# Two-layer network with RWKV, sparse attention, token mixer and FFN stages

A Trainium2 kernel in Tile, and a series of changes to it. Each change is traced through the code, then its result is given.

`build` keeps the activations in eight feature chunks `self.h`, 272 tokens wide, and runs eight stages over them: four FFNs, `rwkv`, `dsa`, `mixer` and `conv_ffn`. Weights arrive in order as blocks of sixteen 128×128 pieces in tag `raw`; each call of `half` takes eight pieces and splits them into a float32r part `hi` on ScalarE and a remainder `lo` on VectorE or GpSimd. `mm3` adds three products per piece into a PSUM tile; the PSUM tags `mm`, `ax` and `po` have four, three and one slots of one bank each. `sumsq` squares the chunks, sums over features with TensorE, takes the inverse root on GpSimd and spreads it over all partitions through a matmul of `self.ones` with scaled identity columns. Tile derives waits from the tiles that instructions read and write, and hands a slot on when every access to its tile is done.

## The inputs

The reference program's inputs, by name, type and shape:

~~~text
x: float32 [1, 256, 1024]
meta: float32 [16, 1024]
norm_g: float32 [2, 3, 1024]
ffn_w_in: float32 [2, 2, 1024, 5632]
ffn_w_out: float32 [2, 2, 2816, 1024]
rk_mix: float32 [1, 6, 1024]
rk_w_r: float32 [1, 1024, 1024]
rk_w_k: float32 [1, 1024, 1024]
rk_w_v: float32 [1, 1024, 1024]
rk_w_o: float32 [1, 1024, 1024]
rk_w0: float32 [1, 1024]
rk_w1: float32 [1, 1024, 64]
rk_w2: float32 [1, 64, 1024]
rk_a0: float32 [1, 1024]
rk_a1: float32 [1, 1024, 64]
rk_a2: float32 [1, 64, 1024]
rk_g1: float32 [1, 1024, 160]
rk_g2: float32 [1, 160, 1024]
rk_k_k: float32 [1, 1024]
rk_k_a: float32 [1, 1024]
rk_r_k: float32 [1, 16, 64]
rk_lnx_g: float32 [1, 1024]
rk_lnx_b: float32 [1, 1024]
at_w_in: float32 [1, 1024, 2120]
at_q_g: float32 [1, 64]
at_k_g: float32 [1, 64]
at_w_o: float32 [1, 1024, 1024]
attn_norm_w_2: float32 [1, 1024]
w_in_2: float32 [1, 1024, 11824]
ret_norm_w_2: float32 [1, 1024]
w_ret_out_2: float32 [1, 1024, 1024]
sc_conv_w_2: float32 [1, 3, 1024]
w_sc_out_2: float32 [1, 1024, 1024]
nsa_cmp_pos_2: float32 [1, 2, 32, 64]
nsa_cmp_w1_2: float32 [1, 2, 2048, 256]
nsa_cmp_w2_2: float32 [1, 2, 256, 64]
w_nsa_out_2: float32 [1, 1024, 1024]
w_mix_out_2: float32 [1, 1024, 1024]
ffn_norm_w_2: float32 [1, 1024]
w_ffn_up_2: float32 [1, 1024, 5632]
ffn_conv_w_2: float32 [1, 3, 5632]
w_ffn_down_2: float32 [1, 2816, 1024]
final_norm_w_2: float32 [1024]
~~~

## The kernel

This version passes the check below. Parts that the changes do not touch are left out, as marked.

~~~python
import math
from contextlib import ExitStack
import numpy as np
import concourse.bass as bass
import concourse.bacc as bacc
import concourse.tile as tile
from concourse import mybir
F32 = mybir.dt.float32
F32R = mybir.dt.float32r
I32 = mybir.dt.int32
AF = mybir.ActivationFunctionType
OP = mybir.AluOpType
AX = mybir.AxisListType
PSUM = bass.MemoryType.PSUM
D = 1024
T = 272
S = 256
M0 = 16
FF = 2816
KC = 8
NEG = -1e30
CDEC = math.exp(-0.5)
def constants():
# ... lines 24 to 60 left out
    ed = np.concatenate([np.tile(np.eye(64), (1, 2)), np.zeros((64, 128))], 0)
    out["c_dsa"] = np.concatenate([np.tile(c64, (2, 1)), np.tile(s64, (2, 1)), r128, dup, ca, cb, ed], 1).astype(f)
    theta = 10000.0 ** (-np.linspace(0.0, 1.0, 64))
    ang = np.arange(S)[:, None] * theta[None, :]
    cr = np.tile(np.cos(ang).T, (2, 1)); sr = np.tile(np.sin(ang).T, (2, 1))
# ... lines 66 to 84 left out
class Program:
    BT = 16
    HT = 8
    def __init__(self, nc, n_blocks, debug=()):
# ... lines 89 to 93 left out
        dt = lambda n, s, kind="ExternalInput": nc.dram_tensor(n, s, F32, kind=kind).ap()
        self.d_w = dt("wst", (n_blocks, 128, self.BT * 128))
        self.d_x = dt("xt", (128, KC, T))
        self.vec_names = {}
        self.d_vec = dt("vecs", (128, self.n_vecs()))
        self.d_small = dt("rk_small", (128, 5376))
        self.d_cmp1 = dt("cmp_w1", (2, 128, 16 * 256))
        self.d_cmp2 = dt("cmp_w2", (128, 2 * 2 * 64))
        self.d_cpos = dt("cmp_pos", (128, 2 * 16))
        self.d_c = {k: dt(k, v.shape) for k, v in self.consts.items()}
        self.d_out = dt("out_t", (128, KC, S), "ExternalOutput")
        scratch = lambda n, s: nc.dram_tensor(n, s, F32, kind="Internal").ap()
        self.d_blk, self.d_blk4 = scratch("blk", (128, 1024)), scratch("blk4", (16, 256))
        self.d_inv, self.d_inv4 = scratch("inv", (2, 128, 1024)), scratch("inv4", (16, 256))
    VECS = (
        [(f"g{i}{j}", 8) for i in range(2) for j in range(3)] + [(f"mix{i}", 8) for i in range(6)]
        + [(n, 8) for n in ("w0", "a0", "k_k", "k_a", "r_k", "lnx_g", "lnx_b")]
        + [("q_g", 1), ("k_g", 1), ("attn2", 8), ("retn", 8)] + [(f"sc{i}", 8) for i in range(3)]
        + [("ffn2", 8)] + [(f"fc{i}", 44) for i in range(3)] + [("fin", 8)]
    )
    def n_vecs(self):
        n = 0
        for name, c in self.VECS:
            self.vec_names[name] = n
            n += c
        return n
    def v(self, name, c=0, rows=slice(0, 128)):
        i = self.vec_names[name] + c
        return self.vecs[rows, i:i + 1]
    def open_stream(self):
        self.cur = None
        self.pos = 0
        self.turn = self.on_pool = 0
    def half(self, specs):
        nc = self.nc
        n = len(specs)
        assert n <= self.HT
        specs = list(specs) + [None] * (self.HT - n)
        hb = self.BT // self.HT
        if self.pos % hb == 0:
            self.raw = self.p_raw.tile([128, self.BT * 128], F32, name="raw", tag="raw", bufs=self.RAW)
            nc.sync.dma_start(out=self.raw, in_=self.d_w[self.pos // hb])
        o = (self.pos % hb) * self.HT * 128
        self.pos += 1
        self.specs += specs
        w = self.HT * 128
        hi = self.p_spl.tile([128, self.HT, 128], F32R, name="whi", tag="whi", bufs=self.SPL)
        lo = self.p_spl.tile([128, self.HT, 128], F32R, name="wlo", tag="wlo", bufs=self.SPL)
        r = self.raw[:, o:o + w].rearrange("p (k m) -> p k m", m=128)
        nc.scalar.activation(hi[:, :n], r[:, :n], AF.Copy)
        self.turn += self.on_pool
        e = nc.vector
        if self.turn >= 1:
            self.turn -= 1
            e = nc.gpsimd
        e.tensor_sub(lo[:, :n], r[:, :n], hi[:, :n].bitcast(F32))
        return hi, lo
    def mm3(self, p, w, i, x, first, last):
        hi, lo = w
        nc = self.nc
        nc.tensor.matmul(p, hi[:, i], x[0], start=first, stop=False)
        nc.tensor.matmul(p, hi[:, i], x[1], start=False, stop=False)
        nc.tensor.matmul(p, lo[:, i], x[0], start=False, stop=last)
    def ps(self, name="mm"):
        return self.p_ps.tile([128, 512], F32, name="ps_" + name, tag=name, bufs={"mm": 4, "ax": 3, "po": 1}[name])
    def gemm(self, specs, X, N):
        p = self.ps()
        w = self.half(specs)
        for k in range(len(specs)):
            self.mm3(p[:, :N], w, k, X[k], k == 0, k == len(specs) - 1)
        return p[:, :N]
    def col(self, name, lead, m, n=KC, k0=0, cols=None, rows=None):
        cols = cols if cols is not None else (m * 128, 128)
        if rows is not None:
            return [(name, lead, rows[k], cols) for k in range(n)]
        return [(name, lead, ((k0 + k) * 128, 128), cols) for k in range(n)]
    def t(self, shape=None, dt=F32, bufs=None, name="t"):
        shape = shape or [128, T]
        return self.p_tmp.tile(shape, dt, name=name, tag="t", bufs=bufs or self.TMP)
    def lab(self, n):
        pass
    def dump(self, name, ap):
        if name in self.debug:
            shape = tuple(ap.shape)
            d = self.nc.dram_tensor("dbg_" + name, shape, F32, kind="ExternalOutput").ap()
            self.nc.sync.dma_start(out=d, in_=ap)
            self.dumps.append("dbg_" + name)
    def rsqrt(self, ms, y, t):
        v = self.nc.vector
        v.tensor_scalar(t.bitcast(I32), ms.bitcast(I32), 1, None, op0=OP.arith_shift_right)
        v.tensor_scalar(y.bitcast(I32), t.bitcast(I32), -1, 0x5F3759DF, op0=OP.mult, op1=OP.add)
        for _ in range(3):
            v.tensor_mul(t, y, y)
            v.scalar_tensor_tensor(t, t, -0.5, ms, op0=OP.mult, op1=OP.mult)
            v.scalar_tensor_tensor(y, t, 1.5, y, op0=OP.add, op1=OP.mult)
    def split_x(self, hi, lo, src, scale=1.0):
        nc = self.nc
        nc.scalar.activation(hi, src, AF.Copy, scale=scale)
        if isinstance(scale, float) and scale == 1.0:
            nc.vector.tensor_sub(lo, src, hi.bitcast(F32))
        else:
            nc.vector.scalar_tensor_tensor(lo, src, scale, hi.bitcast(F32), op0=OP.mult, op1=OP.subtract)
    def x_tiles(self):
        X = []
        self.xt = []
        for i in range(2):
            hi = self.p_x.tile([128, 4, T], F32R, name=f"xh{i}", tag=f"xh{i}")
            lo = self.p_x.tile([128, 4, T], F32R, name=f"xl{i}", tag=f"xl{i}")
            for c in range(4):
                X.append((hi[:, c], lo[:, c]))
        return X
    def rsqrt_pool(self, ms, y, t):
        g = self.nc.gpsimd
        g.tensor_scalar(y.bitcast(I32), ms.bitcast(I32), -0.5, 1597463007.0, op0=OP.mult, op1=OP.add)
        for _ in range(3):
            g.tensor_mul(t, y, y)
            g.tensor_mul(t, t, ms)
            g.tensor_scalar(t, t, -0.5, 1.5, op0=OP.mult, op1=OP.add)
            g.tensor_mul(y, y, t)
    def sumsq(self, t0, by_pe=False):
        nc = self.nc
        G, PE = nc.gpsimd, nc.tensor
        n = T - t0
        blk = [(o, min(o, n - 128)) for o in range(0, n, 128)]
        nb = len(blk)
        p = self.ps("ax")
        sq = self.t(name="sq")[:, :n]
        for c in range(KC):
            h = self.h[c][:, t0:]
            s2 = sq if c == 0 else self.t(name="s2")[:, :n]
            if by_pe:
                nc.scalar.activation(s2, h, AF.Square)
                for i, (o, u) in enumerate(blk):
                    PE.matmul(p[:, i:i + 1], s2[:, u:u + 128], self.onesd[:, 0:1], start=c == 0 and i == 0, stop=c == KC - 1,
                              skip_group_check=True)
                continue
            G.tensor_mul(s2, h, h)
            if c:
                G.tensor_add(sq, sq, s2)
        if not by_pe:
            for i, (o, u) in enumerate(blk):
                PE.matmul(p[:, i:i + 1], sq[:, u:u + 128], self.onesd[:, 0:1], start=True, stop=True)
        r = [self.p_x.tile([128, 4], F32, name=x, tag=x, bufs=2)[:, :nb] for x in ("rms", "rt", "rtm")]
        nc.scalar.activation(r[0], p[:, :nb], AF.Copy, bias=1e-6)
        self.rsqrt_pool(*r)
        self.rt = r[1]
        p = self.ps("ax")
        for i, (o, u) in enumerate(blk):
            d = self.t([128, 128], name="dg")
            w = min(128, n - o)
            G.tensor_scalar(d[:, :w], self.eye[:, o - u:o - u + w], r[1][:, i:i + 1], None, op0=OP.mult)
            PE.matmul(p[:, o:o + w], self.ones, d[:, :w], start=True, stop=True)
        y = self.p_x.tile([128, T], F32, name="rstd", tag="rstd", bufs=1)[:, :n]
        nc.scalar.activation(y, p[:, :n], AF.Copy)
        return y
    def norm_x(self, g, t0, first=False):
        n = T - t0
        X = [(a[:, :n], b[:, :n]) for a, b in self.x_tiles()]
        for c in range(KC):
            self.split_x(X[c][0], X[c][1], self.h[c][:, t0:], self.v(g, c))
        return X, self.sumsq(t0, first)
    def ffn(self, layer, idx, g, t0=0):
        nc = self.nc
        n = T - t0
        with ExitStack() as es:
            P = es.enter_context(self.tc.tile_pool(name="ffn", bufs=1))
            X, rstd = self.norm_x(g, t0, (layer, idx) == (0, 0))
            H = []
            for j in range(22):
                pg = self.gemm(self.col("ffn_w_in", (layer, idx), j), X, n)
                pu = self.gemm(self.col("ffn_w_in", (layer, idx), 22 + j), X, n)
                gt, st, ut = (self.t(name=x)[:, :n] for x in ("gt", "st", "ut"))
                nc.vector.tensor_mul(gt, pg, rstd)
                nc.scalar.activation(st, gt, AF.Silu)
                nc.vector.tensor_mul(ut, pu, rstd)
                nc.gpsimd.tensor_mul(ut, ut, st)
                hh = P.tile([128, n], F32R, name=f"hh{j}")
                hl = P.tile([128, n], F32R, name=f"hl{j}")
                self.split_x(hh, hl, ut)
                H.append((hh, hl))
            for mp in range(4):
                pp = [self.ps(), self.ps()]
                seq = [(k, mi) for k in range(22) for mi in range(2)]
                for b in range(0, 44, 8):
                    part = seq[b:b + 8]
                    w = self.half([("ffn_w_out", (layer, idx), (k * 128, 128), ((2 * mp + mi) * 128, 128)) for k, mi in part])
                    for i, (k, mi) in enumerate(part):
                        self.mm3(pp[mi][:, :n], w, i, H[k], k == 0, k == 21)
                for mi in range(2):
                    c = 2 * mp + mi
                    nc.vector.scalar_tensor_tensor(self.h[c][:, t0:], pp[mi][:, :n], 0.5, self.h[c][:, t0:],
                                                   op0=OP.mult, op1=OP.add)
    def rwkv(self):
        nc, tc = self.nc, self.tc
        V, A, G, PE = nc.vector, nc.scalar, nc.gpsimd, nc.tensor
        es = ExitStack()
        P0 = es.enter_context(tc.tile_pool(name="rk0", bufs=1))
        half = lambda name: [P0.tile([128, 4, T], F32, name=f"{name}{i}", tag=f"{name}{i}") for i in range(2)]
        sig, aa, kk, kr, rr = (half(x) for x in ("sig", "aa", "kk", "kr", "rr"))
        sg, sgb = P0.tile([128, T], F32, name="sg"), P0.tile([32, T], F32, name="sgb")
        cw = P0.tile([128, 400], F32, name="c_wkv")
        nc.sync.dma_start(out=cw, in_=self.d_c["c_wkv"])
        gmask, reset = cw[:, 0:128], cw[:, 128:400]
        pp = lambda arr, p: arr[p // 4][:, p % 4]
        omx = P0.tile([128, 48], F32, name="omx")
        i0 = self.vec_names["mix0"]
        V.tensor_scalar(omx, self.vecs[:, i0:i0 + 48], -1.0, 1.0, op0=OP.mult, op1=OP.add)
        hn = [P0.tile([128, 320], F32, name=f"hn{c}", tag=f"hv{c}") for c in range(KC)]
        rstd = self.sumsq(0)
        for c in range(KC):
            G.memset(hn[c][:, 0:1], 0.0)
            V.scalar_tensor_tensor(hn[c][:, 1:T + 1], self.h[c], self.v("g01", c), rstd, op0=OP.mult, op1=OP.mult)
        def mixed(i, c):
            x = self.t(name="xm")
            A.activation(x, hn[c][:, 1:T + 1], AF.Copy, scale=omx[:, 8 * i + c:8 * i + c + 1])
            V.scalar_tensor_tensor(x, hn[c][:, :T], self.v(f"mix{i}", c), x, op0=OP.mult, op1=OP.add)
            return x
        def mixed_x(i):
            X = self.x_tiles()
            for c in range(KC):
                self.split_x(X[c][0], X[c][1], mixed(i, c))
            return X
        CS = []
        self.lab("lora")
        with ExitStack() as e1:
            P1 = e1.enter_context(tc.tile_pool(name="rk1", bufs=1))
            sm = P1.tile([128, 3328], F32, name="sm")
            nc.sync.dma_start(out=sm, in_=self.d_small[:, 0:3328])
            w1 = sm[:, 0:512].rearrange("p (k m) -> p k m", m=64)
            a1 = sm[:, 512:1024].rearrange("p (k m) -> p k m", m=64)
# ... lines 324 to 326 left out
            for o, i, w in ((0, 1, w1), (64, 4, a1)):
                for c in range(KC):
                    PE.matmul(pl[o:o + 64, :T], w[:, c], mixed(i, c), start=c == 0, stop=c == KC - 1)
            lo = self.t(name="lora")
            A.activation(lo[0:64], pl[0:64, :T], AF.Tanh)
            A.activation(lo[64:128], pl[64:128, :T], AF.Copy)
            self.lab("xk")
            X = mixed_x(2)
# ... lines 335 to 340 left out
            for hf in range(2):
                cs = P0.tile([128, 4, T], F32, name="cs", tag=f"gg{hf}")
# ... lines 343 to 351 left out
            X = mixed_x(0)
# ... lines 353 to 385 left out
        P2 = es.enter_context(tc.tile_pool(name="rk2", bufs=1))
        CH = [(c * 64, 64) for c in range(4)] + [(256, 16)]
        own = lambda par: slice(64 * par, 64 * par + 64)
        W, LK, PC, N, AR = [], [], [], [], []
        gmb = gmask.rearrange("p (a s) -> p a s", a=2)
        for hf in range(2):
            w = P2.tile([128, 4, 2, 2, T], F32, name=f"W{hf}", tag=f"W{hf}")
            lk = P2.tile([128, 4, 4, 2, 64], F32, name=f"LK{hf}")
            W.append(w); LK.append(lk)
            if hf == 0:
                tm = P2.tile([128, 4, 4, T], F32, name="tm", tag="W1")
                pt, pm, pi = (tm[:, i] for i in range(3))
            else:
                pt, pm, pi = (self.p_x.tile([128, 4, T], F32, name="tm", tag=x) for x in ("xh0", "xh1", "xl0"))
# ... lines 400 to 403 left out
            pc = P2.tile([128, 4, 4], F32, name=f"PC{hf}")
# ... lines 405 to 419 left out
            n = P0.tile([128, 4, 256], F32, name=f"N{hf}", tag=f"kk{hf}")
            n4 = P2.tile([128, 4, 16], F32, name=f"Ne{hf}")
            ar = P0.tile([128, 4, T], F32, name=f"AR{hf}", tag=f"sig{hf}")
# ... lines 423 to 460 left out
        X = mixed_x(3)
        self.lab("inv")
        nbt = self.p_raw.tile([128, 2, 32, 32], F32, name="nb", tag="raw", bufs=self.RAW)
# ... lines 464 to 476 left out
        XI, TI = [], []
        for hf in range(2):
            xi = P0.tile([128, 4, 256], F32, name=f"X{hf}", tag=f"aa{hf}")
            xe = P2.tile([128, 4, 16], F32, name=f"Xe{hf}")
            ti = P0.tile([128, 4, 4, 2, 32], F32, name=f"T{hf}", tag=f"kr{hf}")
# ... lines 482 to 495 left out
        vv = [P0.tile([128, 320], F32, name=f"vv{m}", tag=f"hv{m}") for m in range(8)]
# ... lines 497 to 506 left out
        gw = self.p_raw.tile([128, self.BT * 128], F32, name="gw", tag="raw", bufs=self.RAW)
# ... lines 508 to 523 left out
        for hf in range(2):
            n, xi, ti = N[hf], XI[hf][0], TI[hf]
            z = self.p_x.tile([128, 4, 4, 64], F32, name="z", tag=f"xl{hf}")
# ... lines 527 to 543 left out
        vt = self.p_raw.tile([128, 4, 2, 4, 64], F32, name="vt", tag="raw", bufs=self.RAW)
        vt4 = [self.t([128, 4, 64], name="vt4") for _ in range(2)]
        VT = [[vt[:, c, hf] for hf in range(2)] for c in range(4)] + [vt4]
# ... lines 547 to 555 left out
        MV = []
        for hf in range(2):
            mv = self.p_x.tile([128, 4, 2, 64], F32, name="mv", tag=f"xh{hf}")
# ... lines 559 to 561 left out
        for c, (t0, cl) in enumerate(CH):
            for hf in range(2):
# ... lines 564 to 568 left out
                uv = self.p_x.tile([128, 4, 2, 64], F32, name="uv", tag=f"xl{hf}")
# ... lines 570 to 593 left out
                if not last:
# ... lines 595 to 599 left out
                    if c % 2:
                        nxt = self.p_x.tile([128, 4, 2, 64], F32, name="mv", tag=f"xh{hf}")
                    else:
                        nxt = P0.tile([128, 4, 2, 64], F32, name="mv", tag=f"kk{hf}")
# ... lines 604 to 622 left out
        X = self.x_tiles()
# ... lines 624 to 651 left out
    def dsa(self):
        nc, tc = self.nc, self.tc
        V, A, G, PE = nc.vector, nc.scalar, nc.gpsimd, nc.tensor
        es = ExitStack()
        P = es.enter_context(tc.tile_pool(name="dsa", bufs=1))
        ck = P.tile([128, 1344], F32, name="c_dsa")
        nc.sync.dma_start(out=ck, in_=self.d_c["c_dsa"])
        C, Sn, R, RD, ED = ck[:, 0:272], ck[:, 272:544], ck[:, 544:672], ck[0:64, 672:800], ck[0:64, 1216:1344]
        cau = [ck[:, 800:944], ck[:, 944:1216]]
        tab = {}
        for g in ("q_g", "k_g"):
            tab[g] = (P.tile([128, T], F32, name="C" + g), P.tile([128, 128], F32, name="R" + g))
            V.tensor_scalar(tab[g][0], C, self.v(g), None, op0=OP.mult)
            V.tensor_scalar(tab[g][1], R, self.v(g), None, op0=OP.mult)
        X, rstd = self.norm_x("g11", 0)
        XQ = [(a[:, M0:], b[:, M0:]) for a, b in X]
        rq = rstd[:, M0:]
        NK = (144, 272)
        def rope(out, x, rmat, cos, sin, n, tag="ax"):
            p = self.ps(tag)
            PE.matmul(p[:, :n], rmat, x, start=True, stop=True)
            t1, t2 = self.t(name="r1")[:, :n], self.t(name="r2")[:, :n]
            G.tensor_mul(t1, x, cos)
            V.tensor_mul(t2, p[:, :n], sin)
            (V if tag == "ax" else G).tensor_add(out, t1, t2)
        qi = [P.tile([128, S], F32, name=f"qi{m}") for m in range(4)]
        kiw = P.tile([128, T], F32, name="kiw")
        p = self.gemm(self.col("at_w_in", 0, 0, cols=(2048, 72)), X, T)
        V.tensor_mul(kiw, p, rstd)
        ki = P.tile([128, T], F32, name="ki")
        pa, pb = self.ps("ax"), self.ps("ax")
        PE.matmul(pa[:, :T], ED, kiw[0:64], start=True, stop=True)
        PE.matmul(pb[:, :T], RD, kiw[0:64], start=True, stop=True)
        t1 = self.t(name="r1")
        V.tensor_mul(t1, pa[:, :T], C)
        V.tensor_mul(ki, pb[:, :T], Sn)
        V.tensor_add(ki, ki, t1)
        wi = P.tile([128, 2, 8], F32, name="wi")
        p = self.ps("ax")
        for c in range(2):
            PE.matmul(p[:, c * 8:c * 8 + 8], kiw[64:72, M0 + c * 128:M0 + c * 128 + 128], self.eye_f[64:72, 64:72], start=True, stop=True)
        V.tensor_scalar(wi.rearrange("p a b -> p (a b)"), p[:, 0:16], 512 ** -0.5, None, op0=OP.mult)
        for m in range(4):
            p = self.gemm(self.col("at_w_in", 0, 0, cols=(1536 + 128 * m, 128)), XQ, S)
            x = self.t(name="qis")[:, :S]
            V.tensor_mul(x, p, rq)
            rope(qi[m], x, R, C[:, M0:], Sn[:, M0:], S)
        sc = [P.tile([128, NK[c]], F32, name=f"sc{c}") for c in range(2)]
        for hd in range(8):
            r = slice(64 * (hd % 2), 64 * (hd % 2) + 64)
            for c in range(2):
                p = self.ps("ax")
                PE.matmul(p[:, :NK[c]], qi[hd // 2][r, c * 128:(c + 1) * 128], ki[r, :NK[c]], start=True, stop=True)
                rl = self.t(name="rl")[:, :NK[c]]
                A.activation(rl, p[:, :NK[c]], AF.Relu)
                V.scalar_tensor_tensor(sc[c], rl, wi[:, c, hd:hd + 1], cau[c] if hd == 0 else sc[c], op0=OP.mult, op1=OP.add)
        self.on_pool = 0.5
        kr = [P.tile([128, T], F32, name=f"kr{m}") for m in range(2)]
        vt = [P.tile([w, 256], F32, name=f"vt{i}") for i, w in enumerate((16, 128, 128))]
        ps = self.ps("ax")
        for m in range(2):
            p = self.gemm(self.col("at_w_in", 0, 0, cols=(1024 + 128 * m, 128)), X, T)
            x = P.tile([128, T], F32, name=f"ks{m}")
            V.tensor_mul(x, p, rstd)
            sq = self.t(name="k2")
            A.activation(sq, x, AF.Square)
            PE.matmul(ps[0:4, :T], self.hsel[:, m, 0:4], sq, start=m == 0, stop=m == 1)
            rope(kr[m], x, tab["k_g"][1], tab["k_g"][0], Sn, T)
        ms, iv = self.t(name="ms")[0:4], self.t(name="iv")[0:4]
# ... lines 721 to 726 left out
        for m in range(2):
            p = self.gemm(self.col("at_w_in", 0, 0, cols=(1280 + 128 * m, 128)), X, T)
            x = self.t(name="vs")
            V.tensor_mul(x, p, rstd)
            for i, (o, w) in enumerate(((0, 16), (16, 128), (144, 128))):
                p2 = self.ps("ax")
                PE.transpose(p2[0:w, 0:128], x[:, o:o + w], self.eye_f)
                A.activation(vt[i][:, m * 128:(m + 1) * 128], p2[0:w, 0:128], AF.Copy)
        self.lab("datt")
        qr = [P.tile([128, S], F32, name=f"qr{t}") for t in range(8)]
        heads = [(8 * (t // 4) + t % 4, 8 * (t // 4) + 4 + t % 4) for t in range(8)]
        feats = [tuple(range(a * 64, a * 64 + 64)) + tuple(range(b * 64, b * 64 + 64)) for a, b in heads]
        vm = P.tile([128, 256], F32, name="vm")
# ... lines 740 to 742 left out
        p0s = [P.tile([128, 4, 32], F32, name=f"p0{i}") for i in range(2)]
        for i in range(2):
            G.memset(p0s[i], 0.0)
        def query(t, pq, tag):
            p = self.gemm(self.col("at_w_in", 0, 0, cols=feats[t]), XQ, S)
            x = self.t(name="qs")[:, :S]
            V.tensor_mul(x, p, rq)
            sq = self.t(name="q2")[:, :S]
            A.activation(sq, x, AF.Square)
            for c in range(2):
                PE.matmul(pq[:, c * 8 + 2 * (t % 4):c * 8 + 2 * (t % 4) + 2], sq[:, c * 128:(c + 1) * 128], self.hsel[:, 0, 0:2],
                          start=True, stop=True)
            rope(qr[t], x, tab["q_g"][1], tab["q_g"][0][:, M0:], Sn[:, M0:], S, tag)
        def scales(m, pq):
            qs = P.tile([128, 2, 16], F32, name=f"qsc{m}")
            q1, q2 = P.tile([128, 16], F32, name=f"qa{m}"), P.tile([128, 16], F32, name=f"qb{m}")
            V.tensor_scalar(q1, pq[:, 0:16], 1.0, 64e-6, op0=OP.mult, op1=OP.add)
            self.rsqrt_pool(q1, qs[:, 0], q2)
            G.tensor_scalar(qs[:, 1], qs[:, 0], -1.0, None, op0=OP.mult)
            return qs
        OH = [(P.tile([128, 4, S], F32R, name=f"oh{m}"), P.tile([128, 4, S], F32R, name=f"ol{m}")) for m in range(2)]
        def weights(it, qs, m, c, hf):
            r = slice(64 * hf, 64 * hf + 64)
            nk = NK[c]
            E = P.tile([128, 4, T], F32, name="e", tag="e", bufs=2)[:, :, :nk]
            x1 = P.tile([128, 4, 4], F32, name="x1", tag="x1", bufs=2)
# ... lines 769 to 781 left out
        def values(E, p0, m, c, hf, po):
# ... lines 783 to 786 left out
            pt = P.tile([128, 512], F32, name="pt", tag="pt", bufs=3)
# ... lines 788 to 790 left out
            for b in range(1 + c):
# ... lines 792 to 794 left out
                pt = P.tile([128, 512], F32, name="pt", tag="pt", bufs=3)
# ... lines 796 to 802 left out
        def way_out(m, j):
            w = self.half([x for i in range(2) for x in self.col("at_w_o", 0, j + i, n=4, rows=feats[4 * m:4 * m + 4])])
            for i in range(2):
                p = self.ps()[:, :S]
                for k in range(4):
                    self.mm3(p, w, 4 * i + k, (OH[m][0][:, k], OH[m][1][:, k]), k == 0, k == 3)
                V.tensor_add(self.h[j + i][:, M0:], self.h[j + i][:, M0:], p)
# ... lines 810 to 817 left out
        for c in range(2):
            self.dump(f"sc{c}", sc[c])
            m8 = P.tile([128, 8], F32, name=f"m8{c}")
# ... lines 821 to 823 left out
            b = P.tile([128, NK[c]], F32, name=f"mb{c}")
# ... lines 825 to 846 left out
    def mixer(self):
        nc, tc = self.nc, self.tc
        V, A, G, PE = nc.vector, nc.scalar, nc.gpsimd, nc.tensor
        es = ExitStack()
        P = es.enter_context(tc.tile_pool(name="mix", bufs=1))
        X, rstd = self.norm_x("attn2", M0)
        zin = lambda o: self.gemm(self.col("w_in_2", 0, 0, cols=o if len(o) > 2 else o), X, S)
        O_RQ, O_RK, O_RV, O_RG, O_SB, O_SC, O_SX, O_NQ, O_KV, O_NG, O_MG = np.cumsum(
            [0, 512, 512, 1024, 1024, 1024, 1024, 1024, 1024, 1536, 48]).tolist()
        kc = P.tile([128, 4, 16], F32, name="kc")
        vc = P.tile([128, 4, 64], F32, name="vc")
        cn = P.tile([128, 418], F32, name="c_nsa")
# ... lines 859 to 885 left out
        cpos = P.tile([128, 32], F32, name="cpos")
        nc.sync.dma_start(out=cpos, in_=self.d_cpos)
        for kv in range(2):
            w1 = []
            for i in range(2):
                w = P.tile([128, 8, 256], F32, name="cw1", tag=(("yh", "yl"), ("on", "mg"))[kv][i])
                nc.sync.dma_start(out=w, in_=self.d_cmp1[kv, :, 2048 * i:2048 * i + 2048].rearrange("p (k m) -> p k m", m=256))
                w1 += [w[:, k] for k in range(8)]
            cat = [P.tile([128, 2, S], F32, name="cat", tag="e", bufs=self.EB) for _ in range(2)]
# ... lines 895 to 901 left out
            rhs = [P.tile([128, 8, 62], F32, name="crhs", tag="e", bufs=self.EB) for _ in range(2)]
# ... lines 903 to 909 left out
            gl = P.tile([128, 2, 4, 32], F32, name="gl", tag="gl", bufs=2)
# ... lines 911 to 933 left out
            else:
                g4 = [P.tile([128, 4, 128], F32, name="g4", tag="e", bufs=self.EB) for _ in range(2)]
# ... lines 936 to 944 left out
        nq = [P2.tile([128, S], F32, name=f"nq{t}") for t in range(8)]
        heads = [(8 * (t // 4) + t % 4, 8 * (t // 4) + 4 + t % 4) for t in range(8)]
        ksw = [P2.tile([128, 2, S], F32, name=f"ksw{m}") for m in range(2)]
# ... lines 948 to 951 left out
        vsw = [[P2.tile([128, 256], F32, name=f"vsw{b}{c}") for c in range(2)] for b in range(2)]
# ... lines 953 to 959 left out
        gt = P2.tile([128, 2, 48], F32, name="gt")
# ... lines 961 to 969 left out
        ON = []
        p0s = [P.tile([128, 4, 32], F32, name=f"p0{i}") for i in range(2)]
        for i in range(2):
            V.memset(p0s[i], 0.0)
        OH = [(P.tile([128, 4, S], F32R, name=f"oh{m}"), P.tile([128, 4, S], F32R, name=f"ol{m}")) for m in range(2)]
        def weights(it, m, c, hf):
# ... lines 976 to 978 left out
            x1 = P.tile([128, 3, 3, 4], F32, name="x1", tag="x1", bufs=2)
            E = []
            for q in range(4):
# ... lines 982 to 984 left out
                e = P.tile([128, 2, S], F32, name="e", tag="e", bufs=self.EB)[:, :, 0:nk]
# ... lines 986 to 994 left out
            s1 = P.tile([128, 4, 16], F32, name="s1", tag="s1", bufs=2)
# ... lines 996 to 1010 left out
        def values(E, p0, m, c, hf, po):
# ... lines 1012 to 1014 left out
            for b in range(2):
                for kb in range(c + 1):
# ... lines 1017 to 1019 left out
                    pt = P.tile([128, 512], F32, name="pt", tag="pt", bufs=3)
# ... lines 1021 to 1025 left out
            pt0 = P.tile([128, 4, 128], F32, name="pt0", tag="pt", bufs=3)
# ... lines 1027 to 1047 left out
        cr = P.tile([128, 1664], F32, name="c_ret")
# ... lines 1049 to 1052 left out
        for b, o in ((0, O_RQ), (1, O_RK)):
            for h in range(4):
# ... lines 1055 to 1060 left out
                y = P.tile([128, S], F32, name=f"rqk{b}{h}")
# ... lines 1062 to 1065 left out
        rv = [[P.tile([128, 512], F32, name=f"rv{j}{c}") for c in range(2)] for j in range(2)]
        for j in range(2):
            tok_gemm(O_RV + 512 * j, 512, rv[j])
        ONR = []
        mv = P.tile([128, 8, 2], F32, name="rmv")
        ont = P.tile([128, 8, 256], F32, name="on", tag="on")
        for h in range(4):
# ... lines 1073 to 1083 left out
            for c in range(2):
                p = self.ps("mm")
                bs = P.tile([128, 6], F32, name="bs", tag="bs", bufs=4)
# ... lines 1087 to 1094 left out
        va, iv, tv = (P.tile([128, 8], F32, name=x) for x in ("rva", "riv", "rtv"))
# ... lines 1096 to 1100 left out
        ysh = P.tile([128, 8, S], F32R, name="ysh", tag="yh")
        ysl = P.tile([128, 8, S], F32R, name="ysl", tag="yl")
        YS = [(ysh[:, m], ysl[:, m]) for m in range(8)]
# ... lines 1104 to 1120 left out
        mgt = P.tile([128, 8, S], F32, name="mg", tag="mg")
        mg = [mgt[:, m] for m in range(8)]
        nrows = [tuple(h * 64 + d for h in heads[t] for d in range(64)) for t in range(8)]
        def way_out(b, name, Y, rows=None):
            for m in range(8):
                pg = zin((O_MG + 1024 * b + 128 * m, 128))
                z = self.t(name="gz")[:, :S]
                V.tensor_mul(z, pg, rstd)
                A.activation(z, z, AF.Tanh, scale=0.5)
                py = self.gemm(self.col(name, 0, m, rows=rows), Y, S)
                if b == 1:
                    V.scalar_tensor_tensor(mg[m], z, 1.0, py, op0=OP.add, op1=OP.mult)
                else:
                    V.scalar_tensor_tensor(z, z, 1.0, py, op0=OP.add, op1=OP.mult)
                    G.tensor_add(mg[m], mg[m], z)
        way_out(1, "w_sc_out_2", YS)
        yrh = P.tile([128, 8, S], F32R, name="yrh", tag="yh")
        yrl = P.tile([128, 8, S], F32R, name="yrl", tag="yl")
        YR = [(yrh[:, m], yrl[:, m]) for m in range(8)]
# ... lines 1140 to 1157 left out
        MX = [(a[:, :S], b[:, :S]) for a, b in self.x_tiles()]
# ... lines 1159 to 1164 left out
    def conv_ffn(self):
        nc = self.nc
        V, A, G, PE = nc.vector, nc.scalar, nc.gpsimd, nc.tensor
        with ExitStack() as es:
            P = es.enter_context(self.tc.tile_pool(name="cff", bufs=1))
            X, rstd = self.norm_x("ffn2", M0)
            acc = [self.ps() for _ in range(4)]
            H = []
            for j in range(22):
                c2 = []
                for o in (j, 22 + j):
                    p = self.gemm_ax(self.col("w_ffn_up_2", 0, o), X, S)
                    u, y = self.t(name="fu")[:, :S], self.t(name="fy")[:, :S]
                    V.tensor_mul(u, p, rstd)
                    A.activation(y, u, AF.Copy, scale=self.v("fc2", o))
                    V.scalar_tensor_tensor(y[:, 1:], u[:, :S - 1], self.v("fc1", o), y[:, 1:], op0=OP.mult, op1=OP.add)
                    V.scalar_tensor_tensor(y[:, 2:], u[:, :S - 2], self.v("fc0", o), y[:, 2:], op0=OP.mult, op1=OP.add)
                    c2.append(y)
                s = self.t(name="fs")[:, :S]
                A.activation(s, c2[0], AF.Silu)
                G.tensor_mul(s, s, c2[1])
                hh = P.tile([128, S], F32R, name="hh", tag="hh", bufs=4)
                hl = P.tile([128, S], F32R, name="hl", tag="hl", bufs=4)
                self.split_x(hh, hl, s)
                H.append((hh, hl))
                if j > 1:
                    self.down(acc, H, j - 2)
            self.down(acc, H, 20)
            self.down(acc, H, 21)
            for m in range(8):
                a = acc[m // 2][:, (m % 2) * 256:(m % 2) * 256 + 256]
                V.tensor_add(self.h[m][:, M0:], self.h[m][:, M0:], a)
    def gemm_ax(self, specs, X, N):
        p = self.ps("ax")
        w = self.half(specs)
        for k in range(len(specs)):
            self.mm3(p[:, :N], w, k, X[k], k == 0, k == len(specs) - 1)
        return p[:, :N]
    def down(self, acc, H, j):
        PE = self.nc.tensor
        w = self.half([("w_ffn_down_2", 0, (j * 128, 128), (m * 128, 128)) for m in range(8)])
        for m in range(8):
            a = acc[m // 2][:, (m % 2) * 256:(m % 2) * 256 + 256]
            hi, lo = w[0][:, m], w[1][:, m]
            f = j == 0 and m % 2 == 0
            PE.matmul(a, hi, H[j][0], start=f, stop=False, skip_group_check=True)
            PE.matmul(a, hi, H[j][1], start=False, stop=False, skip_group_check=True)
            PE.matmul(a, lo, H[j][0], start=False, stop=j == 21, skip_group_check=True)
    RAW, SPL, TMP, EB = 3, 3, 10, 8
    def build(self, upto=99):
        nc = self.nc
        with tile.TileContext(nc, schedule_with_timeline_sim=True) as tc, ExitStack() as es:
            self.tc = tc
            P = lambda name, **k: es.enter_context(tc.tile_pool(name=name, bufs=1, **k))
            pc, self.p_x, self.p_tmp, self.p_raw, self.p_spl = P("const"), P("x"), P("tmp"), P("raw"), P("spl")
            self.p_ps = P("ps", space=PSUM)
            self.h = []
            for c in range(KC):
                h = pc.tile([128, T], F32, name=f"h{c}")
                nc.sync.dma_start(out=h, in_=self.d_x[:, c])
                self.h.append(h)
            self.vecs = pc.tile([128, self.d_vec.shape[1]], F32, name="vecs")
            nc.sync.dma_start(out=self.vecs, in_=self.d_vec)
            res = pc.tile([128, 1156], F32, name="res")
            nc.sync.dma_start(out=res, in_=self.d_c["c_res"])
            self.eye = self.eye_f = res[:, 0:128]
            self.bones, self.onesd = res[:, 128:256], res[:, 256:384]
            self.hsel = res[:, 384:512].rearrange("p (a b) -> p a b", a=4)
            self.ones, self.own4 = res[:, 1024:1152], res[:, 1152:1156]
            self.back = res[:, 512:1024].rearrange("p (a b) -> p a b", a=4)
            self.open_stream()
            steps = [lambda: self.ffn(0, 0, "g00"), self.rwkv, lambda: self.ffn(0, 1, "g02"),
                     lambda: self.ffn(1, 0, "g10"), self.dsa, lambda: self.ffn(1, 1, "g12", M0),
                     self.mixer, self.conv_ffn]
            for i, s in enumerate(steps):
                if i < upto:
                    s()
                    for c in range(KC):
                        self.dump(f"h{i}_{c}", self.h[c])
            rstd = self.sumsq(M0, True)
            for c in range(KC):
                y = self.t(name="yo")[:, :S]
                nc.vector.scalar_tensor_tensor(y, self.h[c][:, M0:], self.v("fin", c), rstd, op0=OP.mult, op1=OP.mult)
                nc.sync.dma_start(out=self.d_out[:, c], in_=y)
        return self
    def arrays(self, inp):
        f = {k: np.asarray(v) for k, v in inp.items()}
        out = dict(self.consts)
        nb = self.d_w.shape[0]
        ws = np.zeros((nb * self.BT, 128, 128), np.float32)
        sel = lambda s: slice(s[0], s[0] + s[1]) if len(s) == 2 else np.asarray(s)
        assert len(self.specs) <= nb * self.BT, (len(self.specs), nb * self.BT)
        for i, sp in enumerate(self.specs):
            if sp is None:
                continue
            name, lead, rows, cols = sp
            w = f[name][lead]
            t = w[sel(rows)][:, sel(cols)]
            ws[i, :, :t.shape[1]] = t
        out["wst"] = np.ascontiguousarray(ws.reshape(nb, self.BT, 128, 128).transpose(0, 2, 1, 3)).reshape(nb, 128, -1)
        h = np.concatenate([f["meta"], f["x"][0]], 0)
        chunked = lambda v: np.asarray(v).reshape(-1, 128).T
        out["xt"] = np.ascontiguousarray(h.T.reshape(KC, 128, T).transpose(1, 0, 2))
        vec = {f"g{i}{j}": f["norm_g"][i, j] for i in range(2) for j in range(3)}
        vec.update({f"mix{i}": f["rk_mix"][0, i] for i in range(6)})
        vec.update({n: f["rk_" + n][0].reshape(-1) for n in ("w0", "a0", "k_k", "k_a", "r_k", "lnx_g", "lnx_b")})
        vec.update(q_g=np.tile(f["at_q_g"][0], 2), k_g=np.tile(f["at_k_g"][0], 2), attn2=f["attn_norm_w_2"][0],
# ... lines 1272 to 1289 left out
N_BLOCKS = 260
def kernel(**inputs):
    from concourse.bass_utils import run_bass_kernel_spmd
    nc = bacc.Bacc("TRN2", target_bir_lowering=False, num_devices=1)
    prog = Program(nc, N_BLOCKS).build()
    r = run_bass_kernel_spmd(nc, [prog.arrays(inputs)], core_ids=[0])
    o = np.asarray(r.results[0]["out_t"])
    return np.ascontiguousarray(o.transpose(2, 1, 0).reshape(1, S, D))
~~~

## The check

Each version is built for the chip and then run in the instruction-level simulator with its race detector on. The run must end, and the outputs must be finite and agree with the reference within bounds. A version can fail by a data race (a PSUM bank conflict among them), a semaphore race, a deadlock, NaN or inf, wrong values, a read of memory that it has not written, or a refusal by the build. The simulator fills memory that was never written with NaN and refuses most reads of bytes that still belong to an earlier tile. Tile gives a tile its slot at its first write; tiles of one tag take their slots in the order in which the code first writes them, while other ready work may be reordered; a deadlock over slots is found when the kernel is built.

## Change 1, to the kernel above

~~~diff
--- before.py
+++ after.py
@@ -122,17 +122,22 @@
         return self.vecs[rows, i:i + 1]
     def open_stream(self):
         self.cur = None
-        self.pos = 0
+        self.pos = self.rot = 0
         self.turn = self.on_pool = 0
+    def load(self):
+        b = self.pos * self.HT // self.BT
+        self.raw = self.p_raw.tile([128, self.BT * 128], F32, name="raw", tag="raw", bufs=self.RAW)
+        w = self.HT * 128 if b == 0 else self.BT * 128
+        for o in range(0, self.BT * 128, w):
+            self.nc.sync.dma_start(out=self.raw[:, o:o + w], in_=self.d_w[b, :, o:o + w])
     def half(self, specs):
         nc = self.nc
         n = len(specs)
         assert n <= self.HT
         specs = list(specs) + [None] * (self.HT - n)
         hb = self.BT // self.HT
-        if self.pos % hb == 0:
-            self.raw = self.p_raw.tile([128, self.BT * 128], F32, name="raw", tag="raw", bufs=self.RAW)
-            nc.sync.dma_start(out=self.raw, in_=self.d_w[self.pos // hb])
+        if self.pos % hb == 0 and self.pos:
+            self.load()
         o = (self.pos % hb) * self.HT * 128
         self.pos += 1
         self.specs += specs
@@ -210,48 +215,53 @@
             g.tensor_mul(t, t, ms)
             g.tensor_scalar(t, t, -0.5, 1.5, op0=OP.mult, op1=OP.add)
             g.tensor_mul(y, y, t)
-    def sumsq(self, t0, by_pe=False):
+    def sumsq(self, t0, copy=True, act=False):
         nc = self.nc
-        G, PE = nc.gpsimd, nc.tensor
+        A, G, PE = nc.scalar, nc.gpsimd, nc.tensor
         n = T - t0
         blk = [(o, min(o, n - 128)) for o in range(0, n, 128)]
         nb = len(blk)
-        p = self.ps("ax")
-        sq = self.t(name="sq")[:, :n]
+        S2 = []
         for c in range(KC):
             h = self.h[c][:, t0:]
-            s2 = sq if c == 0 else self.t(name="s2")[:, :n]
-            if by_pe:
-                nc.scalar.activation(s2, h, AF.Square)
-                for i, (o, u) in enumerate(blk):
-                    PE.matmul(p[:, i:i + 1], s2[:, u:u + 128], self.onesd[:, 0:1], start=c == 0 and i == 0, stop=c == KC - 1,
-                              skip_group_check=True)
-                continue
-            G.tensor_mul(s2, h, h)
-            if c:
-                G.tensor_add(sq, sq, s2)
-        if not by_pe:
-            for i, (o, u) in enumerate(blk):
-                PE.matmul(p[:, i:i + 1], sq[:, u:u + 128], self.onesd[:, 0:1], start=True, stop=True)
+            s2 = self.t(name="s2")[:, :n]
+            if c > 5 or act:
+                A.activation(s2, h, AF.Square)
+            else:
+                G.tensor_mul(s2, h, h)
+            if 0 < c < 6:
+                G.tensor_add(S2[0], S2[0], s2)
+            else:
+                S2.append(s2)
+        p = self.ps("ax")
+        for i, (o, u) in enumerate(blk):
+            for k, s2 in enumerate(S2):
+                PE.matmul(p[:, i:i + 1], s2[:, u:u + 128], self.onesd[:, 0:1], start=k == 0, stop=k == 2)
         r = [self.p_x.tile([128, 4], F32, name=x, tag=x, bufs=2)[:, :nb] for x in ("rms", "rt", "rtm")]
-        nc.scalar.activation(r[0], p[:, :nb], AF.Copy, bias=1e-6)
+        A.activation(r[0], p[:, :nb], AF.Copy, bias=1e-6)
         self.rsqrt_pool(*r)
         self.rt = r[1]
         p = self.ps("ax")
         for i, (o, u) in enumerate(blk):
             d = self.t([128, 128], name="dg")
             w = min(128, n - o)
-            G.tensor_scalar(d[:, :w], self.eye[:, o - u:o - u + w], r[1][:, i:i + 1], None, op0=OP.mult)
+            e, rc = self.eye[:, o - u:o - u + w], r[1][:, i:i + 1]
+            if i:
+                G.tensor_scalar(d[:, :w], e, rc, None, op0=OP.mult)
+            else:
+                A.activation(d[:, :w], e, AF.Copy, scale=rc)
             PE.matmul(p[:, o:o + w], self.ones, d[:, :w], start=True, stop=True)
+        if not copy:
+            return p[:, :n]
         y = self.p_x.tile([128, T], F32, name="rstd", tag="rstd", bufs=1)[:, :n]
-        nc.scalar.activation(y, p[:, :n], AF.Copy)
+        A.activation(y, p[:, :n], AF.Copy)
         return y
-    def norm_x(self, g, t0, first=False):
+    def norm_x(self, g, t0, act=False):
         n = T - t0
         X = [(a[:, :n], b[:, :n]) for a, b in self.x_tiles()]
         for c in range(KC):
             self.split_x(X[c][0], X[c][1], self.h[c][:, t0:], self.v(g, c))
-        return X, self.sumsq(t0, first)
+        return X, self.sumsq(t0, act=act)
     def ffn(self, layer, idx, g, t0=0):
         nc = self.nc
         n = T - t0
@@ -299,7 +309,7 @@
         i0 = self.vec_names["mix0"]
         V.tensor_scalar(omx, self.vecs[:, i0:i0 + 48], -1.0, 1.0, op0=OP.mult, op1=OP.add)
         hn = [P0.tile([128, 320], F32, name=f"hn{c}", tag=f"hv{c}") for c in range(KC)]
-        rstd = self.sumsq(0)
+        rstd = self.sumsq(0, False, True)
         for c in range(KC):
             G.memset(hn[c][:, 0:1], 0.0)
             V.scalar_tensor_tensor(hn[c][:, 1:T + 1], self.h[c], self.v("g01", c), rstd, op0=OP.mult, op1=OP.mult)
@@ -1195,7 +1205,8 @@
                 a = acc[m // 2][:, (m % 2) * 256:(m % 2) * 256 + 256]
                 V.tensor_add(self.h[m][:, M0:], self.h[m][:, M0:], a)
     def gemm_ax(self, specs, X, N):
-        p = self.ps("ax")
+        self.rot = (self.rot + 1) % 4
+        p = self.ps("po" if self.rot == 3 else "ax")
         w = self.half(specs)
         for k in range(len(specs)):
             self.mm3(p[:, :N], w, k, X[k], k == 0, k == len(specs) - 1)
@@ -1218,14 +1229,16 @@
             P = lambda name, **k: es.enter_context(tc.tile_pool(name=name, bufs=1, **k))
             pc, self.p_x, self.p_tmp, self.p_raw, self.p_spl = P("const"), P("x"), P("tmp"), P("raw"), P("spl")
             self.p_ps = P("ps", space=PSUM)
-            self.h = []
-            for c in range(KC):
-                h = pc.tile([128, T], F32, name=f"h{c}")
-                nc.sync.dma_start(out=h, in_=self.d_x[:, c])
-                self.h.append(h)
-            self.vecs = pc.tile([128, self.d_vec.shape[1]], F32, name="vecs")
+            nv = self.d_vec.shape[1]
+            self.vecs = pc.tile([128, nv], F32, name="vecs")
+            h = pc.tile([128, KC, T], F32, name="h")
+            self.h = [h[:, c] for c in range(KC)]
+            res = pc.tile([128, 1156], F32, name="res")
             nc.sync.dma_start(out=self.vecs, in_=self.d_vec)
-            res = pc.tile([128, 1156], F32, name="res")
+            for c in range(0, KC, 2):
+                nc.sync.dma_start(out=h[:, c:c + 2], in_=self.d_x[:, c:c + 2])
+            self.open_stream()
+            self.load()
             nc.sync.dma_start(out=res, in_=self.d_c["c_res"])
             self.eye = self.eye_f = res[:, 0:128]
             self.bones, self.onesd = res[:, 128:256], res[:, 256:384]
~~~

The change loads the first weight block in `build` through a new `load`, sums squares in `sumsq` through three partial tiles on two engines, lets it return PSUM, and rotates `gemm_ax` over two tags. Two things are to be checked: whether `self.raw` holds the block that `half` reads at every `self.pos`, and whether each column of `p` sums exactly the three tiles of `S2`.

`open_stream` sets `self.pos` to 0 and `load` does not change it, so the call in `build` takes block 0 and fills its tile by two transfers of 1024 columns. The second `open_stream` leaves `self.raw` alone. With `hb` at 2, the first `half` skips `load` because of `and self.pos` and reads columns 0 to 1023; at 1 it reads 1024 to 2047; at 2, 4 and 6 `load` takes blocks 1, 2 and 3. Each `half` reads its own block.

In `sumsq` chunk 0 opens `S2[0]`, chunks 1 to 5 are added to it, and 6 and 7 are appended: three tiles, `k` from 0 to 2. `k` is the inner loop, so column `i` is complete before column `i + 1` starts. The Trainium skill's page "PSUM — Partial Sum Buffer" states that a starting matmul clears written bits, not data, so finished columns keep their sums.

In `gemm_ax` each `ax` or `po` tile is freed by its `tensor_mul`, so the rotation only waits. Among the printed calls `rwkv` alone passes `copy` False; its eight `scalar_tensor_tensor` read that tile as their one PSUM tensor and depend on no later `ax` tile.

Verdict: it passes the check.

Result: the version passed the check.

## Change 2, on top of change 1

~~~diff
--- before.py
+++ after.py
@@ -1245,7 +1245,6 @@
             self.hsel = res[:, 384:512].rearrange("p (a b) -> p a b", a=4)
             self.ones, self.own4 = res[:, 1024:1152], res[:, 1152:1156]
             self.back = res[:, 512:1024].rearrange("p (a b) -> p a b", a=4)
-            self.open_stream()
             steps = [lambda: self.ffn(0, 0, "g00"), self.rwkv, lambda: self.ffn(0, 1, "g02"),
                      lambda: self.ffn(1, 0, "g10"), self.dsa, lambda: self.ffn(1, 1, "g12", M0),
                      self.mixer, self.conv_ffn]
@@ -1254,7 +1253,7 @@
                     s()
                     for c in range(KC):
                         self.dump(f"h{i}_{c}", self.h[c])
-            rstd = self.sumsq(M0, True)
+            rstd = self.sumsq(M0, False, True)
             for c in range(KC):
                 y = self.t(name="yo")[:, :S]
                 nc.vector.scalar_tensor_tensor(y, self.h[c][:, M0:], self.v("fin", c), rstd, op0=OP.mult, op1=OP.mult)
~~~

The change removes the second `open_stream` call from `build` and makes the final `sumsq` square on ScalarE and return its PSUM tile uncopied. Two things are to be checked: whether the stream state left by the earlier `open_stream` and `load` is what the first `half` needs, and whether the returned `p` is a legal, still valid operand for all eight final `scalar_tensor_tensor` calls.

The earlier `open_stream` sets `self.pos`, `self.rot`, `self.turn` and `self.on_pool` to 0. `load` follows it, computes `b` = 0 and fills all 2048 columns of `self.raw` without touching any of those four. Between there and the first `half` no call moves the stream, so the removed line would only have written the same zeros again. The first `half` has `self.pos` 0, skips `load`, and reads columns 0 to 1023 of block 0.

`self.sumsq(M0, False, True)` squares all eight chunks on ScalarE, still forms three tiles in `S2`, and returns `p[:, :256]` from tag `ax`. In each final operation `self.h[c][:, M0:]` lies in SBUF, `self.v("fin", c)` is a one-column scalar, and `rstd` is the only tensor in PSUM. The Trainium skill's page "PSUM — Partial Sum Buffer" allows VectorE one PSUM tensor input and does not count such scalars.

`p` holds fp32 in one bank, both its matmuls precede the reads by Tile's dependency, and no later `self.ps` call takes its slot. All eight chunks read the same factors.

Verdict: it passes the check.

Result: the version passed the check.

## Change 3, to the kernel above

~~~diff
--- before.py
+++ after.py
@@ -673,7 +673,7 @@
             t1, t2 = self.t(name="r1")[:, :n], self.t(name="r2")[:, :n]
             G.tensor_mul(t1, x, cos)
             V.tensor_mul(t2, p[:, :n], sin)
-            (V if tag == "ax" else G).tensor_add(out, t1, t2)
+            V.tensor_add(out, t1, t2)
         qi = [P.tile([128, S], F32, name=f"qi{m}") for m in range(4)]
         kiw = P.tile([128, T], F32, name="kiw")
         p = self.gemm(self.col("at_w_in", 0, 0, cols=(2048, 72)), X, T)
@@ -705,7 +705,17 @@
                 rl = self.t(name="rl")[:, :NK[c]]
                 A.activation(rl, p[:, :NK[c]], AF.Relu)
                 V.scalar_tensor_tensor(sc[c], rl, wi[:, c, hd:hd + 1], cau[c] if hd == 0 else sc[c], op0=OP.mult, op1=OP.add)
-        self.on_pool = 0.5
+        mb = []
+        for c in range(2):
+            self.dump(f"sc{c}", sc[c])
+            m8 = P.tile([128, 8], F32, name=f"m8{c}")
+            for _ in range(8):
+                V.max(m8, sc[c])
+                V.match_replace(sc[c], m8, sc[c], -3e38)
+            b = P.tile([128, NK[c]], F32, name=f"mb{c}")
+            V.tensor_scalar(b, sc[c], -2e38, NEG, op0=OP.is_gt, op1=OP.mult)
+            V.tensor_add(b, b, cau[c])
+            mb.append(b)
         kr = [P.tile([128, T], F32, name=f"kr{m}") for m in range(2)]
         vt = [P.tile([w, 256], F32, name=f"vt{i}") for i, w in enumerate((16, 128, 128))]
         ps = self.ps("ax")
~~~

The change puts the last add of `rope` on VectorE always, removes the `on_pool` setting in `dsa`, and inserts the top-key rounds and the `mb` masks right after the scores. Two things are to be checked: whether the `mb` that `weights` uses comes from exactly eight `max`/`match_replace` rounds on each `sc[c]`, and whether `half` splits weights correctly without that `on_pool` value.

The inserted block runs `V.max(m8, sc[c])` and `V.match_replace(sc[c], m8, sc[c], -3e38)` eight times, in place. Each round removes eight values, so 64 entries per row of `sc[c]` become -3e38 before `kr` is allocated. The diff takes nothing away further down: after `way_out` the kernel still has its own `for c in range(2):` block, which dumps `sc[c]` and allocates `m8` with eight columns and `b` named `mb{c}` again.

That later block works on the same `sc[c]`, which no printed line restores. The scores it is meant to rank from the top have lost their 64 best; its `m8` begins at rank 65, not 1. Selection thus goes past eight rounds per `sc[c]`, and the mask built there no longer stands for the 64 best keys. The masked attention weighs a different key set, and `way_out` adds the result to `self.h`.

The split is unharmed: `self.on_pool` only decides which engine runs `e.tensor_sub`, with the same operands. The add in `rope` likewise only changes engine. The run ends with finite, wrong outputs.

Verdict: it gives wrong values.

Result: the version gave wrong values.

~~~text
output 0 (1, 256, 1024): relative error 1.021e+00 (under 2e-2 is asked for); farthest at (0, 118, 961): -39.527462005615234 for 70.2328872680664
~~~
